# A change to a kernel

A Trainium2 kernel in Tile. Each change is traced through the code before it is run; then its result is given, and at the end why.

## The inputs

From the reference program:

~~~python
D_MODEL = 1024
BATCH = 1
SEQ = 1024
DEPTH = 1
GRID_W = 64
D_MIX = D_MODEL
ATTN_WIDTH = D_MIX // 2
REC_WIDTH = D_MIX - ATTN_WIDTH
HEAD_DIM = 128
N_Q_HEADS = ATTN_WIDTH // HEAD_DIM
N_KV_HEADS = 2
KV_GROUPS = N_Q_HEADS // N_KV_HEADS
ROPE_THETA = 10000.0
ROPE_AXIS_DIM = HEAD_DIM // 2
Q_BLOCK = 128
REC_HEAD_DIM = 128
N_REC_HEADS = REC_WIDTH // REC_HEAD_DIM
REC_CHUNK = 64
D_FF = 2816
EPS = 1e-6
IN_SPLITS = (N_Q_HEADS * HEAD_DIM,
             N_KV_HEADS * HEAD_DIM,
             N_KV_HEADS * HEAD_DIM,
             REC_WIDTH,
             REC_WIDTH,
             REC_WIDTH,
             REC_WIDTH,
             REC_WIDTH)
D_IN_MIX = 512 + 256 + 256 + 5 * 512
kernel_name = "hybrid_gqa_hgrn2_macaron_encoder"
_drawn_inputs = setup_inputs
def setup_inputs(seed: int = 0) -> dict:
    key = jax.random.key(seed)
    ks = jax.random.split(key, 16)
    nrm = lambda k, shape, s: jax.random.normal(k, shape, jnp.float32) * s
    gain = lambda k, shape: 1.0 + 0.02 * jax.random.normal(k, shape, jnp.float32)
    return {
        "x": nrm(ks[0], (BATCH, SEQ, D_MODEL), 1.0),
        "ffn1_norm": gain(ks[1], (DEPTH, D_MODEL)),
        "ffn1_w_in": nrm(ks[2], (DEPTH, D_MODEL, 2 * D_FF), D_MODEL ** -0.5),
        "ffn1_w_out": nrm(ks[3], (DEPTH, D_FF, D_MODEL), D_FF ** -0.5),
        "mix_norm": gain(ks[4], (DEPTH, D_MODEL)),
        "w_in_mix": nrm(ks[5], (DEPTH, D_MODEL, D_IN_MIX), D_MODEL ** -0.5),
        "attn_q_norm": gain(ks[6], (DEPTH, HEAD_DIM)),
        "attn_k_norm": gain(ks[7], (DEPTH, HEAD_DIM)),
        "attn_out_norm": gain(ks[8], (DEPTH, ATTN_WIDTH)),
        "rec_lb_logits": nrm(ks[9], (2, DEPTH + 1, REC_WIDTH), 0.5),
        "rec_out_norm": gain(ks[10], (DEPTH, REC_HEAD_DIM)),
        "w_out_mix": nrm(ks[11], (DEPTH, D_MIX, D_MODEL), D_MIX ** -0.5),
        "ffn2_norm": gain(ks[12], (DEPTH, D_MODEL)),
        "ffn2_w_in": nrm(ks[13], (DEPTH, D_MODEL, 2 * D_FF), D_MODEL ** -0.5),
        "ffn2_w_out": nrm(ks[14], (DEPTH, D_FF, D_MODEL), D_FF ** -0.5),
        "final_norm": gain(ks[15], (DEPTH, D_MODEL)),
    }
def setup_inputs(seed=0):
    import zlib
    import numpy as np
    out = dict(_drawn_inputs(seed))
    spreads = {}
    factors = {'ffn1_norm': 4.564,
     'attn_q_norm': 5.253,
     'attn_k_norm': 5.18,
     'attn_out_norm': 5.48,
     'rec_out_norm': 7.65,
     'ffn2_norm': 8.0,
     'final_norm': 2.865}
    for name, (base, spread) in spreads.items():
        noise = np.random.default_rng([zlib.crc32(name.encode()), seed]).standard_normal(out[name].shape)
        drawn = base * np.exp(spread * noise) if base else spread * noise
        out[name] = __import__('jax').numpy.asarray(drawn.astype(out[name].dtype))
    for name, factor in factors.items():
        out[name] = (out[name] * factor).astype(out[name].dtype)
    return out
~~~

## The kernel

This version passes the check below.

~~~python
from contextlib import ExitStack
from itertools import count
import numpy as np
import concourse.bacc as _bacc
import concourse.bass as bass
import concourse.tile as tile
from concourse import mybir
from concourse.bass_utils import run_bass_kernel_spmd as _run
from concourse.masks import make_identity
F32 = mybir.dt.float32
F32R = mybir.dt.float32r
I32 = mybir.dt.int32
U8 = mybir.dt.uint8
AF = mybir.ActivationFunctionType
ALU = mybir.AluOpType
AX = mybir.AxisListType
PSUM = bass.MemoryType.PSUM
P = 128
T = 1024
D = 1024
NT = T // P
NK = D // P
DFF = 2816
NF = DFF // P
HD = 128
NQ = 4
NKV = 2
NREC = 4
NCH = T // P
EPS = 1e-6
RS_SCALE = 2.0 ** -28
RS_MAGIC = 0x5F3759DF - (1 << 23) - (1 << 31)
WHOLE = (slice(0, D),)
HALVES = (slice(0, D // 2), slice(D // 2, D))
LEVELS = (1, 2, 4, 8, 16, 32, 64)
C_AQ, C_AK, C_AV = 0, 512, 768
C_RQ, C_RF, C_RB, C_RI, C_RG = 1024, 1536, 2048, 2560, 3072
class Trunk:
    def __init__(self, ctx, tc, io):
        self.tc, self.nc, self.io = tc, tc.nc, io
        nc = self.nc
        pool = lambda name, **kw: ctx.enter_context(tc.tile_pool(name=name, **kw))
        self.const = pool("const", bufs=1)
        self.gpool = pool("gains", bufs=1)
        self.hpool = pool("h", bufs=4)
        self.wpool = pool("w", bufs=3)
        self.stat = pool("stat", bufs=4)
        self.dpool = pool("scratch", bufs=1, space=bass.MemoryType.DRAM)
        self.ident = self.const.tile([P, P], F32, name="ident")
        make_identity(nc, self.ident)
        self.banks = {}
    def open_psum(self, ctx, prefix, **spec):
        for tag, (bufs, width) in spec.items():
            pool = ctx.enter_context(
                self.tc.tile_pool(name=f"{prefix}_{tag}", bufs=bufs, space=PSUM, reuse_waits="tile")
            )
            self.banks[tag] = (pool, width)
    def ps(self, name, tag="pp"):
        pool, width = self.banks[tag]
        return pool.tile([P, width], F32, name=name, tag=tag)
    def rstd(self, ss, n, width, tag):
        nc = self.nc
        work = self.stat.tile([P, 9, n], F32, name=f"rs_{tag}", tag=f"rs{n}")
        parts = iter(work[:, i, :] for i in range(9))
        v, t, w = next(parts), next(parts).bitcast(I32), next(parts)
        nc.vector.tensor_scalar(v, ss, RS_SCALE / width, RS_SCALE * EPS, ALU.mult, ALU.add)
        nc.vector.tensor_single_scalar(t, v.bitcast(I32), 1, op=ALU.logical_shift_right)
        nc.vector.tensor_scalar(w.bitcast(I32), t, -1, RS_MAGIC, ALU.mult, ALU.add)
        for c in (0.75, 3.0 * 2.0 ** -4, 3.0 * 2.0 ** -10):
            q, y = next(parts), next(parts)
            if n == 1:
                nc.vector.scalar_tensor_tensor(
                    out=q, in0=w, scalar=v, in1=w, op0=ALU.mult, op1=ALU.mult
                )
            else:
                nc.vector.tensor_mul(q, w, w)
                nc.vector.tensor_mul(q, q, v)
            nc.vector.scalar_tensor_tensor(
                out=y, in0=q, scalar=-c, in1=w, op0=ALU.add, op1=ALU.mult
            )
            w = y
        return w
    def split(self, hl, src, lo_engine=None):
        nc = self.nc
        nc.scalar.copy(hl[:, 0, :], src)
        (lo_engine or nc.vector).tensor_sub(hl[:, 1, :], src, hl[:, 0, :].bitcast(F32))
    def gain_row(self, name):
        g = self.gpool.tile([P, D], F32, name=f"g_{name}", tag="gain")
        self.nc.sync.dma_start(g, self.io[name].partition_broadcast(P))
        return g
    def new_h(self, name):
        return [
            [self.hpool.tile([P, NK, 512], F32R, name=f"{name}_{half}_{j}", tag="h") for j in range(2)]
            for half in range(2)
        ]
    def row_rstd(self, x, junk, name, parts=WHOLE):
        n = len(parts)
        ss = self.stat.tile([P, n], F32, name=f"ss_{name}", tag=f"ss{n}")
        for i, cols in enumerate(parts):
            self.nc.scalar.activation(
                junk[:, cols], x[:, cols], AF.Square, accum_out=ss[:, i : i + 1]
            )
        if n == 2:
            self.nc.vector.tensor_add(ss[:, 0:1], ss[:, 0:1], ss[:, 1:2])
        return self.rstd(ss[:, 0:1], 1, D, name)
    def norm_rows(self, x, gain, xn, name, parts=WHOLE, junk=None):
        r = self.row_rstd(x, xn if junk is None else junk, name, parts)
        for cols in parts:
            self.nc.vector.scalar_tensor_tensor(
                out=xn[:, cols], in0=x[:, cols], scalar=r, in1=gain[:, cols],
                op0=ALU.mult, op1=ALU.mult,
            )
    def rows_to_h(self, xn, h, t, name, tag="ph"):
        nc = self.nc
        width = self.banks[tag][1]
        half, c = divmod(t, 4)
        sl = slice(c * P, (c + 1) * P)
        for j in range(D // width):
            pt = self.ps(f"pt_{name}_{t}_{j}", tag)
            n = width // P
            for k in range(n):
                i = (j * n + k) * P
                nc.tensor.transpose(pt[:, k * P : (k + 1) * P], xn[:, i : i + P], self.ident)
            ptv = pt.rearrange("p (k t) -> p k t", t=P)
            hi, lo = (h[half][i][:, j * n : (j + 1) * n, sl] for i in range(2))
            nc.scalar.copy(hi, ptv)
            nc.vector.tensor_sub(lo, ptv, hi.bitcast(F32))
    def load_split(self, src, shape, name, pool=None, tag="whl", lo_engine=None):
        raw = self.wpool.tile([P, 1024], F32, name=f"raw_{name}", tag="raw")
        self.nc.sync.dma_start(raw.rearrange("p (a b) -> p a b", b=shape[1]), src)
        hl = (pool or self.wpool).tile([P, 2, 1024], F32R, name=f"hl_{name}", tag=tag)
        self.split(hl, raw, lo_engine)
        return hl
    def proj_T(self, out, hl, h, half, cols=slice(0, 512)):
        nc = self.nc
        for k in range(NK):
            ks = slice(k * P, (k + 1) * P)
            for i, (a, b) in enumerate(((0, 0), (0, 1), (1, 0))):
                nc.tensor.matmul(
                    out, hl[:, a, ks], h[half][b][:, k, cols],
                    start=(k == 0 and i == 0), stop=(k == NK - 1 and i == 2),
                )
    def ffn(self, name, x, h, pools, done, start=None, mid=None):
        nc, io = self.nc, self.io
        w_in = io[f"{name}_w_in"].rearrange("(k p) c -> p k c", p=P)
        w_out = io[f"{name}_w_out"]
        blocks = [[0, 1], [2, 3]] + [list(range(i, i + 3)) for i in range(4, NF, 3)]
        act, wo = {}, {}
        def up_load(f, where=None, **kw):
            return [
                self.load_split(
                    w_in[:, :, j * DFF + f * P : j * DFF + (f + 1) * P], (NK, P), f"{name}_in_{f}_{j}",
                    where() if where else None, **kw,
                )
                for j in range(2)
            ]
        turn = count()
        def out_pool():
            return pools[f"wo{next(turn) % 3}"]
        def early_pool():
            n = next(turn)
            return pools["wo2" if n == 2 else "w1"]
        def up_half(f, hl, half):
            pg = self.ps(f"{name}_pg_{f}_{half}")
            self.proj_T(pg[:, 0:512], hl[0], h, half)
            self.proj_T(pg[:, 512:1024], hl[1], h, half)
            gated(f, half, pg)
        def gated(f, half, pg):
            if half == 0:
                act[f] = pools["act"].tile([P, 2, T], F32R, name=f"{name}_act_{f}", tag="act")
            sg = pools["tmp"].tile([P, 512], F32, name=f"{name}_sg_{f}_{half}", tag="sg")
            nc.scalar.activation(sg, pg[:, 0:512], AF.Silu)
            nc.vector.tensor_mul(sg, sg, pg[:, 512:1024])
            self.split(act[f][:, :, half * 512 : (half + 1) * 512], sg, nc.gpsimd)
        def up_tile(f):
            hl = up_load(f)
            for half in range(2):
                up_half(f, hl, half)
        def load_out(f):
            src = w_out[f * P : (f + 1) * P, :].rearrange("p (a b) -> p a b", b=1024)
            wo[f] = self.load_split(src, (1, 1024), f"{name}_out_{f}", out_pool())
        def down(block, last):
            for t in range(NT):
                ts = slice(t * P, (t + 1) * P)
                py = self.ps(f"{name}_py_{block[0]}_{t}")
                for d in range(2):
                    ds = slice(d * 512, (d + 1) * 512)
                    for f in block:
                        for i, (a, b) in enumerate(((0, 0), (0, 1), (1, 0))):
                            nc.tensor.matmul(
                                py[:, ds], act[f][:, a, ts], wo[f][:, b, ds],
                                start=(f == block[0] and i == 0), stop=(f == block[-1] and i == 2),
                            )
                for cols in HALVES if last else WHOLE:
                    nc.vector.scalar_tensor_tensor(
                        out=x[t][:, cols], in0=py[:, cols], scalar=0.5, in1=x[t][:, cols],
                        op0=ALU.mult, op1=ALU.add,
                    )
                if last:
                    done(t)
            if last:
                done(NT)
        first, pg = {}, {}
        for half in range(2):
            for quarter in range(2):
                if start:
                    with self.tc.high_priority():
                        start(2 * half + quarter)
                for f in blocks[0]:
                    if half == 0 and quarter == 0:
                        where = out_pool if f == 0 else early_pool if "w1" in pools else None
                        first[f] = up_load(f, where, lo_engine=nc.gpsimd if start else None)
                    if quarter == 0:
                        pg[f] = self.ps(f"{name}_pg_{f}_{half}")
                    for j in range(2):
                        lo = j * 512 + quarter * 256
                        self.proj_T(
                            pg[f][:, lo : lo + 256], first[f][j], h, half,
                            slice(quarter * 256, (quarter + 1) * 256),
                        )
                    if quarter == 1:
                        gated(f, half, pg[f])
        for n, b in enumerate(blocks):
            for f in b:
                load_out(f)
            nxt = blocks[n + 1] if n + 1 < len(blocks) else []
            if nxt:
                up_tile(nxt[0])
            down(b, not nxt)
            for f in nxt[1:]:
                up_tile(f)
            if n == 1 and mid:
                mid()
    def vectors(self, tmp):
        nc, io = self.nc, self.io
        n_lb = 2 * 2 * NREC
        rows = tmp.tile([n_lb + NQ, P], F32, name="rows", tag="xn")
        nc.sync.dma_start(rows[:n_lb, :], io["rec_lb_logits"].rearrange("s j (h p) -> (s j h) p", p=P))
        nc.sync.dma_start(rows[n_lb:, :], io["attn_out_norm"].rearrange("(h p) -> h p", p=P))
        pt = self.ps("rows_T", "ph")
        n = n_lb + NQ
        nc.tensor.transpose(pt[:, :n], rows, self.ident[:n, :n])
        cols = self.const.tile([P, n], F32, name="cols")
        nc.vector.tensor_copy(cols, pt[:, :n])
        self.attn_gain = cols[:, n_lb:n]
        lg = cols[:, :n_lb].rearrange("p (s j h) -> p s j h", j=2, h=NREC)
        mx = self.const.tile([P, 2, 1, NREC], F32, name="lb_max")
        nc.vector.tensor_max(mx, lg[:, :, 0:1, :], lg[:, :, 1:2, :])
        e = self.const.tile([P, 2, 2, NREC], F32, name="lb_exp")
        for j in range(2):
            nc.vector.tensor_sub(e[:, :, j : j + 1, :], lg[:, :, j : j + 1, :], mx)
        nc.scalar.activation(e, e, AF.Exp)
        den = self.const.tile([P, 2, 1, NREC], F32, name="lb_den")
        nc.vector.tensor_add(den, e[:, :, 0:1, :], e[:, :, 1:2, :])
        nc.vector.reciprocal(den, den)
        self.lb = self.const.tile([P, 2, 1, NREC], F32, name="lb")
        nc.vector.tensor_mul(self.lb, e[:, :, 0:1, :], den)
        self.one_lb = self.const.tile([P, 2, 1, NREC], F32, name="one_lb")
        nc.vector.tensor_scalar(self.one_lb, self.lb, -1.0, 1.0, ALU.mult, ALU.add)
        self.masks = self.const.tile([P, len(LEVELS), P], U8, name="masks")
        mf = tmp.tile([P, len(LEVELS), P], F32, name="masks_f", tag="xn")
        nc.sync.dma_start(mf, io["level_masks"].rearrange("l s t -> s l t"))
        nc.vector.tensor_copy(self.masks, mf)
        self.ones = self.const.tile([P, 1], F32, name="ones")
        nc.vector.memset(self.ones, 1.0)
        self.small = {}
        for key in ("attn_q_norm", "attn_k_norm", "rec_out_norm"):
            g = self.const.tile([P, HD], F32, name=f"g_{key}")
            nc.sync.dma_start(g, io[key].partition_broadcast(P))
            self.small[key] = g
        gq = self.small["attn_q_norm"]
        nc.vector.tensor_scalar_mul(gq, gq, HD ** -0.5)
    def scratch(self, name, shape):
        return self.dpool.tile(list(shape), F32, name=f"d_{name}", tag=f"d_{name}")
    def natural(self, h, c0, name, evac):
        nc = self.nc
        w = self.io["w_in_mix"].rearrange("(k p) c -> p k c", p=P)
        hl = [
            self.load_split(w[:, 4 * j : 4 * j + 4, c0 : c0 + 256], (4, 256), f"{name}_w{j}")
            for j in range(2)
        ]
        for half in range(2):
            ps = self.ps(f"{name}_ps{half}").rearrange("p (t c) -> p t c", c=256)
            for tt in range(4):
                ts = slice(tt * P, (tt + 1) * P)
                for k in range(NK):
                    ws = slice((k % 4) * 256, (k % 4 + 1) * 256)
                    for i, (a, b) in enumerate(((0, 0), (0, 1), (1, 0))):
                        nc.tensor.matmul(
                            ps[:, tt, :], h[half][a][:, k, ts], hl[k // 4][:, b, ws],
                            start=(k == 0 and i == 0), stop=(k == NK - 1 and i == 2),
                        )
            evac(half, ps)
    def rec_proj(self, h, n, pools):
        nc = self.nc
        w = self.io["w_in_mix"].rearrange("(k p) c -> p k c", p=P)
        q = pools["q"].tile([P, T], F32, name=f"rq_{n}", tag="q")
        f = pools["f"].tile([P, 2, T], F32, name=f"rf_{n}", tag="f")
        for j, c in enumerate((C_RF, C_RB, C_RQ)):
            c += n * P
            hl = self.load_split(w[:, :, c : c + P], (NK, P), f"rec_w_{n}_{j}")
            ps = self.ps(f"rec_ps_{n}_{j}")
            for half in range(2):
                self.proj_T(ps[:, half * 512 : (half + 1) * 512], hl, h, half)
            if j == 2:
                nc.scalar.copy(q, ps)
            else:
                nc.scalar.activation(f[:, j, :], ps, AF.Sigmoid)
                nc.vector.tensor_scalar(
                    f[:, j, :], f[:, j, :], self.one_lb[:, j, :, n], self.lb[:, j, :, n],
                    ALU.mult, ALU.add,
                )
        return q, f
    def hgrn(self, n, q, f, v, pools, out):
        nc = self.nc
        ff, fb = (f[:, j, :].rearrange("p (b two) -> p b two", two=2) for j in range(2))
        qv = q.rearrange("p (b two) -> p b two", two=2)
        x = pools["x"].tile([P, 3, 2, T], F32, name=f"hx_{n}", tag="x")
        pair = lambda buf, kq: x[:, buf, kq, :].rearrange("p (b two) -> p b two", two=2)
        for fd, buf_even in ((ff, 0), (fb, 1)):
            for par in range(2):
                buf = buf_even if par == 0 else 1 - buf_even
                nc.scalar.activation(
                    pair(buf, 0)[:, :, par], fd[:, :, par], AF.Copy, bias=1.0, scale=-1.0
                )
                nc.vector.tensor_mul(
                    pair(1 - buf, 1)[:, :, par], fd[:, :, par], qv[:, :, par]
                )
        kd = pools["t4"].tile([P, T], F32, name=f"kd_{n}", tag="t4")
        nc.gpsimd.tensor_add(kd, x[:, 0, 0, :], x[:, 1, 0, :])
        pd = self.ps(f"diag_{n}", "ph")
        for c in range(NCH):
            cs = slice(c * P, (c + 1) * P)
            nc.tensor.matmul(pd[:, cs], kd[:, cs], q[:, cs], start=True, stop=True)
        a = pools["A"].tile([P, T], F32, name=f"A_{n}", tag="A")
        nc.scalar.copy(a, pd)
        av = a.rearrange("p (c t) -> p c t", t=P)
        tot, cur = f, 0
        rest = x[:, 1]
        for lv, hw in enumerate(LEVELS):
            now, nxt = x[:, cur], x[:, 2 - cur]
            pl = self.ps(f"lv_{n}_{hw}", "ph")
            for c in range(NCH):
                cs = slice(c * P, (c + 1) * P)
                nc.tensor.matmul(pl[:, cs], now[:, 0, cs], now[:, 1, cs], start=True, stop=True)
            last = hw == LEVELS[-1]
            nq = 2 if last else 4
            nb = T // (nq * hw)
            view = lambda z: z.rearrange("p k (b q h) -> p k b q h", q=nq, h=hw)
            nowv, nxtv, restv = view(now), view(nxt), view(rest)
            swap = slice(1, 2) if last else slice(1, 3)
            grp = lambda z: z[:, :, :, swap, :].rearrange("p k b q h -> p k b (q h)")
            nc.scalar.copy(grp(nxtv), grp(restv))
            tv = tot.rearrange("p d (b q) -> p d b q", q=nq)
            for qd in ((0, 1) if last else (0, 3, 1, 2)):
                dst = (nxtv if qd in (0, 3) else restv)[:, :, :, qd, :]
                src = nowv[:, :, :, qd, :]
                sib = tv[:, :, :, qd ^ 1 : (qd ^ 1) + 1]
                d0 = qd & 1
                if d0 and lv == 0:
                    for k in range(2):
                        nc.vector.tensor_mul(
                            dst[:, k], src[:, k], sib[:, 1 - k].broadcast_to([P, nb, hw])
                        )
                else:
                    nc.vector.tensor_mul(
                        dst, src, sib[:, d0 : d0 + 2].broadcast_to([P, 2, nb, hw])
                    )
            plv = pl.rearrange("p (c t) -> p c t", t=P)
            if last:
                for lo, hi in ((slice(0, hw), slice(hw, P)), (slice(hw, P), slice(0, hw))):
                    nc.scalar.copy(av[lo, :, hi], plv[lo, :, hi])
            else:
                nc.vector.copy_predicated(
                    av, self.masks[:, lv : lv + 1, :].broadcast_to([P, NCH, P]), plv
                )
            nt = T // (2 * hw)
            new = pools["tot"].tile([P, 3, nt], F32, name=f"tot_{n}_{hw}", tag=f"tot{lv % 2}")
            t2 = tot.rearrange("p d (b two) -> p d b two", two=2)
            if lv == 0:
                nc.vector.tensor_mul(new[:, 0:2, :], t2[:, :, :, 0], t2[:, :, :, 1])
                nc.scalar.copy(new[:, 2, :], new[:, 0, :])
            else:
                nc.vector.tensor_mul(new, t2[:, :, :, 0], t2[:, :, :, 1])
            tot, cur = new, 2 - cur
        fk_bq, bk_fq, dead = x[:, cur], rest, x[:, 2 - cur]
        kt = []
        for j, src in enumerate((fk_bq, bk_fq)):
            pt = self.ps(f"ktp_{n}_{j}", "ph")
            for c in range(NCH):
                cs = slice(c * P, (c + 1) * P)
                nc.tensor.transpose(pt[:, cs], src[:, 0, cs], self.ident)
            t = pools["t4"].tile([P, T], F32, name=f"kt_{n}_{j}", tag="t4")
            nc.scalar.copy(t, pt)
            kt.append(t)
        vs = v[:, :, n * HD : (n + 1) * HD]
        for j, order in enumerate((range(NCH - 1), range(NCH - 1, 0, -1))):
            pu = self.ps(f"U_{n}_{j}", "ph")
            prev = None
            for c in order:
                cs = slice(c * P, (c + 1) * P)
                nc.tensor.matmul(pu[:, cs], kt[j][:, cs], vs[:, c, :], start=True, stop=True)
            for c in order:
                cs = slice(c * P, (c + 1) * P)
                to = c + 1 if j == 0 else c - 1
                dst = dead[:, j, to * P : (to + 1) * P]
                if prev is None:
                    nc.vector.tensor_copy(dst, pu[:, cs])
                else:
                    nc.vector.scalar_tensor_tensor(
                        out=dst, in0=prev, scalar=tot[:, j, c : c + 1], in1=pu[:, cs],
                        op0=ALU.mult, op1=ALU.add,
                    )
                prev = dst
        po = self.ps(f"o_{n}", "ph")
        for c in range(NCH):
            cs = slice(c * P, (c + 1) * P)
            terms = [(a[:, cs], vs[:, c, :])]
            if c > 0:
                terms.append((bk_fq[:, 1, cs], dead[:, 0, cs]))
            if c < NCH - 1:
                terms.append((fk_bq[:, 1, cs], dead[:, 1, cs]))
            for i, (l, r) in enumerate(terms):
                nc.tensor.matmul(po[:, cs], l, r, start=(i == 0), stop=(i == len(terms) - 1))
        o = pools["t4"].tile([P, T], F32, name=f"on_{n}", tag="t4")
        self.head_norm(o, po, NCH, self.small["rec_out_norm"], f"rec{n}")
        nc.sync.dma_start(
            out.rearrange("(c p) e -> p c e", p=P), o.rearrange("p (c e) -> p c e", e=HD)
        )
    def head_norm(self, o, ps, n, gain, name):
        nc = self.nc
        nc.scalar.activation(o, ps, AF.Square)
        ov = o.rearrange("p (c e) -> p c e", e=HD)
        ss = self.stat.tile([P, n], F32, name=f"ss_{name}", tag="ss8")
        nc.vector.tensor_reduce(ss, ov, AX.X, ALU.add)
        r = self.rstd(ss, n, HD, name)
        nc.vector.tensor_mul(
            ov, ps.rearrange("p (c e) -> p c e", e=HD), r.unsqueeze(2).broadcast_to([P, n, HD])
        )
        nc.gpsimd.tensor_mul(ov, ov, gain.unsqueeze(1).broadcast_to([P, n, HD]))
    def mixer_in(self, h, pools, d):
        nc = self.nc
        v = pools["v"].tile([P, NCH, 512], F32, name="v_rec", tag="v")
        for c in range(2):
            nc_ = slice(c * 256, (c + 1) * 256)
            self.natural(
                h, C_RI + c * 256, f"ri{c}",
                lambda half, ps: nc.scalar.copy(v[:, half * 4 : half * 4 + 4, nc_], ps),
            )
        def roped(dst, gain, c0, name):
            def evac(half, ps):
                x, xs = (
                    pools["st"].tile([P, T], F32, name=f"{name}{half}_{i}", tag="st") for i in range(2)
                )
                rope = pools["rope"].tile([P, 2, 4, HD], F32, name=f"rope_{name}{half}", tag="rope")
                for j in range(2):
                    nc.sync.dma_start(
                        rope[:, j],
                        self.io["rope"][j][half * 512 : (half + 1) * 512, :].rearrange(
                            "(t p) e -> p t e", p=P
                        ),
                    )
                self.head_norm(x, ps.rearrange("p t c -> p (t c)"), 8, gain, f"{name}{half}")
                xv = x.rearrange("p (a two e) -> p a two e", two=2, e=32)
                sv = xs.rearrange("p (a two e) -> p a two e", two=2, e=32)
                for i in range(2):
                    nc.scalar.copy(sv[:, :, i, :], xv[:, :, 1 - i, :])
                shape = [P, 4, 2, HD]
                cos, sin = (rope[:, j].unsqueeze(2).broadcast_to(shape) for j in range(2))
                x4 = x.rearrange("p (t n e) -> p t n e", n=2, e=HD)
                s4 = xs.rearrange("p (t n e) -> p t n e", n=2, e=HD)
                nc.vector.tensor_mul(x4, x4, cos)
                nc.gpsimd.tensor_mul(s4, s4, sin)
                nc.vector.tensor_add(x, x, xs)
                for i in range(2):
                    tp = half * 2 + i
                    nc.sync.dma_start(
                        dst[tp][:, c0 : c0 + 256].rearrange("(t p) c -> p t c", p=P),
                        x[:, i * 512 : (i + 1) * 512].rearrange("p (t c) -> p t c", c=256),
                    )
            return evac
        def plain(dst, c0, func, name):
            def evac(half, ps):
                x = pools["st"].tile([P, 4, 256], F32, name=f"{name}{half}", tag="st")
                nc.scalar.activation(x, ps, func)
                nc.sync.dma_start(
                    dst[half][:, c0 : c0 + 256].rearrange("(t p) c -> p t c", p=P), x
                )
            return evac
        def aq(c):
            self.natural(h, C_AQ + c * 256, f"aq{c}",
                         roped(d["q"], self.small["attn_q_norm"], c * 256, f"aq{c}"))
        def ak():
            self.natural(h, C_AK, "ak", roped(d["k"], self.small["attn_k_norm"], 0, "ak"))
        def av():
            self.natural(h, C_AV, "av", plain(d["v"], 0, AF.Copy, "av"))
        def rg(c):
            self.natural(h, C_RG + c * 256, f"rg{c}", plain(d["g"], c * 256, AF.Silu, f"rg{c}"))
        fill = [[], [lambda: aq(0)], [lambda: aq(1)], [ak], [av, lambda: rg(0), lambda: rg(1)]]
        qf = self.rec_proj(h, 0, pools)
        for n in range(NREC):
            with self.tc.high_priority():
                self.hgrn(n, *qf, v, pools, d["rec"][n])
            if n + 1 < NREC:
                qf = self.rec_proj(h, n + 1, pools)
            for f in fill[n + 1]:
                f()
    def attention(self, d, pools, gain2, h2):
        nc, io = self.nc, self.io
        s4 = lambda name, tag: pools[tag].tile([P, 1024], F32, name=name, tag=tag)
        w_out = io["w_out_mix"]
        def out_units(r0, name, lo_engine):
            units = []
            for j in range(4):
                r = r0 + j * P
                src = w_out[r : r + P, :].rearrange("p (a b) -> p a b", b=1024)
                where = (pools["wo"], "wo") if j == 3 else (None, "whl")
                units.append(self.load_split(src, (1, 1024), f"{name}{j}", *where, lo_engine=lo_engine))
            return units
        kT = self.hpool.tile([P, 2, NKV, T], F32R, name="kT", tag="h")
        vt = self.hpool.tile([P, 2, 2, 1024], F32R, name="v_attn", tag="h")
        def k_tile(kv):
            raw = s4(f"kraw{kv}", "xn" if kv else "p")
            for tp in range(4):
                nc.sync.dma_start(
                    raw[:, tp * 256 : (tp + 1) * 256].rearrange("p (t e) -> p t e", e=HD),
                    d["k"][tp][:, kv * HD : (kv + 1) * HD].rearrange("(t p) e -> p t e", p=P),
                )
            pt = self.ps(f"kTp{kv}")
            for t in range(NT):
                nc.tensor.transpose(pt[:, t * P : (t + 1) * P], raw[:, t * P : (t + 1) * P], self.ident)
            self.split(kT[:, :, kv, :], pt)
        def v_tiles():
            for j in range(2):
                raw = s4(f"vraw{j}", "p")
                nc.sync.dma_start(
                    raw.rearrange("p (t c) -> p t c", c=256),
                    d["v"][j].rearrange("(t p) c -> p t c", p=P),
                )
                self.split(vt[:, j], raw)
        def q_tile(tp):
            raw = s4(f"qraw{tp}", "p")
            nc.sync.dma_start(
                raw.rearrange("p (t c) -> p t c", c=512), d["q"][tp].rearrange("(t p) c -> p t c", p=P)
            )
            pt = self.ps(f"qTp{tp}")
            for n in range(NQ):
                for tt in range(2):
                    o, i = n * 256 + tt * P, tt * 512 + n * P
                    nc.tensor.transpose(pt[:, o : o + P], raw[:, i : i + P], self.ident)
            qT = pools["qT"].tile([P, 2, 1024], F32R, name=f"qT{tp}", tag="qT")
            self.split(qT, pt)
            return qT
        def softmax(tp, n, tt, qT):
            kv = n // (NQ // NKV)
            nm = f"{tp}_{n}_{tt}"
            qs = slice(n * 256 + tt * P, n * 256 + (tt + 1) * P)
            ps = self.ps(f"s{nm}")
            for j in range(2):
                if j:
                    yield
                ks = slice(j * 512, (j + 1) * 512)
                for i, (a, b) in enumerate(((0, 0), (0, 1), (1, 0))):
                    nc.tensor.matmul(
                        ps[:, ks], qT[:, a, qs], kT[:, b, kv, ks], start=(i == 0), stop=(i == 2)
                    )
            neg_max = self.stat.tile([P, 1], F32, name=f"nmax{nm}", tag="nmax")
            nc.vector.tensor_reduce(neg_max, ps, AX.X, ALU.max, negate=True)
            p = s4(f"p{nm}", "p")
            den = self.stat.tile([P, 1], F32, name=f"den{nm}", tag="den")
            nc.scalar.activation(p, ps, AF.Exp, bias=neg_max, accum_out=den)
            rd = self.stat.tile([P, 1], F32, name=f"rd{nm}", tag="rd")
            nc.vector.reciprocal(rd, den)
            nc.gpsimd.tensor_scalar_mul(p[:, 0:512], p[:, 0:512], rd)
            nc.scalar.mul(p[:, 512:], p[:, 512:], rd)
            yield p
        def transposed(p, out, tp, n, tt, j):
            pt = self.ps(f"ptp{tp}_{n}_{tt}_{j}", "b")
            for t in range(4):
                i = (j * 4 + t) * P
                nc.tensor.transpose(pt[:, t * P : (t + 1) * P], p[:, i : i + P], self.ident)
            src = pt.rearrange("p (s t) -> p s t", t=P)
            hi, lo = (out[j][:, i, :, tt * P : (tt + 1) * P] for i in range(2))
            nc.scalar.copy(hi, src)
            nc.vector.tensor_sub(lo, src, hi.bitcast(F32))
        def values(tp, n, pT, oT, sq):
            kv = n // (NQ // NKV)
            ps = self.ps(f"pv{tp}_{n}", "b")[:, 0:256]
            for st in range(NT):
                j, i4 = divmod(st, 4)
                vs = slice(i4 * 256 + kv * HD, i4 * 256 + (kv + 1) * HD)
                for i, (a, b) in enumerate(((0, 0), (0, 1), (1, 0))):
                    nc.tensor.matmul(
                        ps, vt[:, j, a, vs], pT[j][:, b, i4, :],
                        start=(st == 0 and i == 0), stop=(st == NT - 1 and i == 2),
                    )
            g = self.attn_gain[:, n : n + 1]
            hi = oT[:, 0, n, :]
            nc.scalar.mul(hi, ps, g)
            nc.vector.scalar_tensor_tensor(
                out=oT[:, 1, n, :], in0=ps, scalar=g, in1=hi.bitcast(F32),
                op0=ALU.mult, op1=ALU.subtract,
            )
            if n == 0:
                nc.scalar.activation(sq, ps, AF.Square)
            else:
                s1 = pools["sq"].tile([P, 256], F32, name=f"sq{tp}_{n}", tag="sq")
                nc.scalar.activation(s1, ps, AF.Square)
                nc.gpsimd.tensor_add(sq, sq, s1)
        def project(lhs, units, name, evac):
            for dd in range(2):
                ds = slice(dd * 512, (dd + 1) * 512)
                py = self.ps(f"{name}_{dd}", "o")
                for n in range(4):
                    for i, (a, b) in enumerate(((0, 0), (0, 1), (1, 0))):
                        nc.tensor.matmul(
                            py, lhs(a, n), units[n][:, b, ds],
                            start=(n == 0 and i == 0), stop=(n == 3 and i == 2),
                        )
                evac(ds, py)
        def rec_out(t, units):
            sl = slice(t * P, (t + 1) * P)
            rg = s4(f"rg{t}", "rg")
            for n in range(NREC):
                nc.sync.dma_start(rg[:, n * HD : (n + 1) * HD], d["rec"][n][sl, :])
            hs = slice((t % 4) * P, (t % 4 + 1) * P)
            nc.sync.dma_start(rg[:, 512:], d["g"][t // 4][hs, :])
            x1 = s4(f"x1_{t}", "x1")
            nc.sync.dma_start(x1, d["x1"][t])
            nc.gpsimd.tensor_mul(rg[:, 0:512], rg[:, 0:512], rg[:, 512:])
            pt = self.ps(f"rT{t}", "o")
            for n in range(NREC):
                ns = slice(n * P, (n + 1) * P)
                nc.tensor.transpose(pt[:, ns], rg[:, ns], self.ident)
            rT = pools["rT"].tile([P, 2, 512], F32R, name=f"recT{t}", tag="rT")
            self.split(rT, pt)
            project(
                lambda a, n: rT[:, a, n * P : (n + 1) * P], units, f"py{t}",
                lambda ds, py: nc.vector.tensor_add(x1[:, ds], py, x1[:, ds]),
            )
            nc.sync.dma_start(d["x2"][t], x1)
        def attn_scale(tp, sq):
            pss = self.ps(f"oss{tp}", "o")
            for tt in range(2):
                nc.tensor.matmul(
                    pss[:, tt : tt + 1], sq[:, tt * P : (tt + 1) * P], self.ones, start=True, stop=True
                )
            return self.rstd(pss[:, 0:2], 2, NQ * HD, f"ao{tp}")
        def attn_out(tp, tt, oT, r, units):
            t = tp * 2 + tt
            x = s4(f"x2_{t}", "xs")
            nc.sync.dma_start(x, d["x2"][t])
            project(
                lambda a, n: oT[:, a, n, tt * P : (tt + 1) * P], units, f"pa{t}",
                lambda ds, py: nc.vector.scalar_tensor_tensor(
                    out=x[:, ds], in0=py, scalar=r[:, tt : tt + 1], in1=x[:, ds],
                    op0=ALU.mult, op1=ALU.add,
                ),
            )
            nc.sync.dma_start(d["x3"][t], x)
            return x
        def to_ffn(t, x, xn=None):
            if xn is None:
                xn = pools["xn"].tile([P, D], F32, name=f"xn_n2_{t}", tag="xn")
            self.norm_rows(x, gain2, xn, f"n2_{t}")
            return lambda: self.rows_to_h(xn, h2, t, "n2", "o")
        rec_units = out_units(NQ * HD, "wor", nc.vector)
        seq = [(tp, n, tt) for tp in range(4) for n in range(NQ) for tt in range(2)]
        qT, oT, sq, p, pT, scale = {}, {}, {}, {}, {}, {}
        units, late = None, []
        def stage_a(i):
            tp, n, tt = seq[i]
            if (n, tt) == (0, 0):
                oT[tp] = pools["oT"].tile([P, 2, NQ, 256], F32R, name=f"oT{tp}", tag="oT")
                sq[tp] = pools["sq"].tile([P, 256], F32, name=f"ssq{tp}", tag="ssq")
            return softmax(tp, n, tt, qT[tp])
        def finish_a(i, steps):
            for p[i] in steps:
                pass
        with self.tc.high_priority():
            k_tile(0)
            qT[0] = q_tile(0)
            finish_a(0, stage_a(0))
            v_tiles()
            finish_a(1, stage_a(1))
            k_tile(1)
        for i, (tp, n, tt) in enumerate(seq):
            if i + 2 < len(seq):
                if seq[i + 2][1:] == (0, 0):
                    qT[tp + 1] = q_tile(tp + 1)
                ahead = stage_a(i + 2)
                next(ahead)
            if tt == 0:
                pT[i] = [
                    pools["pt"].tile([P, 2, 4, 256], F32R, name=f"pT{tp}_{n}_{j}", tag="pt")
                    for j in range(2)
                ]
            pair = i - tt
            transposed(p[i], pT[pair], tp, n, tt, 0)
            if i + 2 < len(seq):
                finish_a(i + 2, ahead)
            transposed(p[i], pT[pair], tp, n, tt, 1)
            if tt == 1:
                values(tp, n, pT[pair], oT[tp], sq[tp])
            if i < NT:
                rec_out(i, rec_units)
            if i == NT:
                units = out_units(0, "woa", nc.vector)
            if tp > 0 and (n, tt) in ((1, 0), (1, 1)):
                if tt == 0:
                    scale[tp - 1] = attn_scale(tp - 1, sq[tp - 1])
                x = attn_out(tp - 1, tt, oT[tp - 1], scale[tp - 1], units)
                t = 2 * tp - 2 + tt
                if tp < 3:
                    to_ffn(t, x)()
                else:
                    late.append(x)
        scale[3] = attn_scale(3, sq[3])
        xn = pools["oT"].tile([P, 2, D], F32, name="xn_late", tag="oT")
        for t in (4, 6):
            if t == 6:
                late = [attn_out(3, tt, oT[3], scale[3], units) for tt in range(2)]
            for f in [to_ffn(t + tt, late[tt], xn[:, tt]) for tt in range(2)]:
                f()
def open_pools(ctx, tc, prefix, **spec):
    return {
        key: ctx.enter_context(tc.tile_pool(name=f"{prefix}_{key}", bufs=bufs, reuse_waits="tile"))
        for key, bufs in spec.items()
    }
def trunk_kernel(tc, io):
    nc = tc.nc
    with ExitStack() as ctx:
        k = Trunk(ctx, tc, io)
        k.open_psum(ctx, "all", pp=(2, 1024))
        rows = lambda a: [a[t * P : (t + 1) * P, :] for t in range(NT)]
        d = {key: rows(k.scratch(key, (T, D))) for key in ("x1", "x2", "x3")}
        d["rec"] = [k.scratch(f"rec{n}", (T, HD)) for n in range(NREC)]
        d["q"] = [k.scratch(f"q{i}", (256, 512)) for i in range(4)]
        d["k"] = [k.scratch(f"k{i}", (256, 256)) for i in range(4)]
        d["v"] = [k.scratch(f"v{i}", (512, 256)) for i in range(2)]
        d["g"] = [k.scratch(f"g{i}", (512, 512)) for i in range(2)]
        out, x_in = rows(io["out"]), rows(io["x"])
        ffn_spec = dict(act=4, x=8, xn=2, wo0=1, wo1=1, wo2=1, tmp=1)
        with ExitStack() as c1:
            pools = open_pools(c1, tc, "f1", **ffn_spec)
            k.open_psum(c1, "f1", ph=(2, 1024))
            gain = []
            h = k.new_h("h1")
            hm = k.new_h("hm")
            x = [pools["x"].tile([P, D], F32, name=f"x_{t}", tag="x") for t in range(NT)]
            gain_m = []
            def load_x(t0):
                for t in range(t0, t0 + 4):
                    nc.sync.dma_start(x[t], x_in[t])
                    if t == 0:
                        gain.append(k.gain_row("ffn1_norm"))
            def start(quarter):
                if quarter == 0:
                    load_x(0)
                for t in (2 * quarter, 2 * quarter + 1):
                    pool, tag = (pools["act"], "act") if quarter < 2 else (pools["xn"], "xn")
                    xn = pool.tile([P, D], F32, name=f"xn_n0_{t}", tag=tag)
                    k.norm_rows(x[t], gain[0], xn, f"n0_{t}")
                    k.rows_to_h(xn, h, t, "n0")
                if quarter == 0:
                    load_x(4)
            def mid():
                gain_m.append(k.gain_row("mix_norm"))
                k.vectors(pools["xn"])
            xns = {}
            def to_mixer(t):
                if t < NT:
                    nc.sync.dma_start(d["x1"][t], x[t])
                    xns[t] = pools["xn"].tile([P, D], F32, name=f"xn_n1_{t}", tag="xn")
                    k.norm_rows(x[t], gain_m[0], xns[t], f"n1_{t}", HALVES)
                if t > 0:
                    k.rows_to_h(xns[t - 1], hm, t - 1, "n1")
            k.ffn("ffn1", x, h, pools, to_mixer, start, mid)
        with ExitStack() as c2:
            pools = open_pools(c2, tc, "m1", st=2, t4=2, v=1, x=1, A=1, rope=1, tot=1, q=2, f=2)
            k.open_psum(c2, "m1", ph=(2, 1024))
            k.mixer_in(hm, pools, d)
        with ExitStack() as c3:
            pools = open_pools(
                c3, tc, "m2", pt=3, qT=1, oT=2, xs=2, wo=1, x1=1, rT=1, rg=2, xn=1, p=3, sq=1
            )
            k.open_psum(c3, "m2", b=(2, 512), o=(2, 512))
            gain2 = k.gain_row("ffn2_norm")
            h2 = k.new_h("h2")
            k.attention(d, pools, gain2, h2)
        with ExitStack() as c4:
            pools = open_pools(c4, tc, "f2", act=4, x=8, wo0=1, wo1=1, wo2=1, w1=1, tmp=1)
            k.open_psum(c4, "f2", ph=(2, 1024))
            gain3 = k.gain_row("final_norm")
            x = []
            for t in range(NT):
                xt = pools["x"].tile([P, D], F32, name=f"x3_{t}", tag="x")
                nc.sync.dma_start(xt, d["x3"][t])
                x.append(xt)
            def finish(t):
                if t == NT:
                    return
                parts = HALVES if t == NT - 1 else WHOLE
                junk = k.ps(f"junk_{t}", "ph")
                if t < NT - 2:
                    nc.scalar.mul(x[t], x[t], k.row_rstd(x[t], junk, f"fin_{t}"))
                    nc.gpsimd.tensor_mul(x[t], x[t], gain3)
                else:
                    k.norm_rows(x[t], gain3, x[t], f"fin_{t}", parts, junk)
                for cols in parts:
                    nc.sync.dma_start(out[t][:, cols], x[t][:, cols])
            k.ffn("ffn2", x, h2, pools, finish)
_INS = (
    "x", "ffn1_norm", "ffn1_w_in", "ffn1_w_out", "mix_norm", "w_in_mix", "attn_q_norm", "attn_k_norm",
    "attn_out_norm", "rec_lb_logits", "rec_out_norm", "w_out_mix", "ffn2_norm", "ffn2_w_in",
    "ffn2_w_out", "final_norm",
)
def shape_constants():
    f = np.float32
    t = np.arange(T)
    inv = f(10000.0) ** (-np.arange(0, 64, 2, dtype=f) / f(64))
    ar = (t // 64).astype(f)[:, None] * inv[None, :].astype(f)
    ac = (t % 64).astype(f)[:, None] * inv[None, :].astype(f)
    cos = np.concatenate([np.cos(ar), np.cos(ar), np.cos(ac), np.cos(ac)], axis=1)
    sin = np.concatenate([-np.sin(ar), np.sin(ar), -np.sin(ac), np.sin(ac)], axis=1)
    i = np.arange(P)
    masks = [
        ((i[:, None] // (2 * h)) == (i[None, :] // (2 * h))) & ((i[:, None] // h) != (i[None, :] // h))
        for h in LEVELS
    ]
    return {
        "rope": np.stack([cos, sin]).astype(f),
        "level_masks": np.stack(masks).astype(f),
    }
def layout(inputs):
    arrays = {}
    for name in _INS:
        a = np.asarray(inputs[name])
        arrays[name] = np.ascontiguousarray(a if name == "rec_lb_logits" else a[0])
    arrays.update(shape_constants())
    return arrays
def kernel(**inputs):
    nc = _bacc.Bacc("TRN2", target_bir_lowering=False, num_devices=1)
    arrays, io = {}, {}
    for name, a in layout(inputs).items():
        arrays[f"in_{name}"] = a
        io[name] = nc.dram_tensor(
            f"in_{name}", a.shape, mybir.dt.from_np(a.dtype), kind="ExternalInput"
        ).ap()
    io["out"] = nc.dram_tensor("out_x", (T, D), F32, kind="ExternalOutput").ap()
    with tile.TileContext(nc, schedule_with_timeline_sim=True) as tc:
        trunk_kernel(tc, io)
    r = _run(nc, [arrays], core_ids=[0])
    return r.results[0]["out_x"].reshape(1, T, D)
~~~

## The check

Each version is built for the chip and then run in the instruction-level simulator with its race detector on. The run must end, and the outputs must be finite and agree with the reference within bounds. A version can fail by a data race, a semaphore race, a deadlock, NaN or inf, wrong values, a read of memory that it has not written, or a refusal by the build. The simulator fills memory that was never written with NaN and refuses most reads of bytes that still belong to an earlier tile. Tile gives a tile its slot at its first write; tiles of one tag take their slots in the order in which the code first writes them, while other ready work may be reordered; a deadlock over slots is found when the kernel is built.

## Change 1, to the kernel above

~~~diff
--- before.py
+++ after.py
@@ -706,15 +706,15 @@
                 rec_out(i, rec_units)
             if i == NT:
                 units = out_units(0, "woa", nc.vector)
-            if tp > 0 and (n, tt) in ((1, 0), (1, 1)):
-                if tt == 0:
+            u = i % 8
+            if tp > 0 and u in (2, 3):
+                half = (2, 3).index(u)
+                if half == 0:
                     scale[tp - 1] = attn_scale(tp - 1, sq[tp - 1])
-                x = attn_out(tp - 1, tt, oT[tp - 1], scale[tp - 1], units)
-                t = 2 * tp - 2 + tt
-                if tp < 3:
-                    to_ffn(t, x)()
-                else:
-                    late.append(x)
+                late.append(attn_out(tp - 1, half, oT[tp - 1], scale[tp - 1], units))
+            if 0 < tp < 3 and u in (2, 3):
+                half = (2, 3).index(u)
+                to_ffn(2 * tp - 2 + half, late.pop(0))()
         scale[3] = attn_scale(3, sq[3])
         xn = pools["oT"].tile([P, 2, D], F32, name="xn_late", tag="oT")
         for t in (4, 6):
~~~

### Trace

1. The diff, in order. There is one hunk, inside the `for i, (tp, n, tt) in enumerate(seq)` loop of `attention`.
 - The guard `(n, tt) in ((1, 0), (1, 1))` becomes `u = i % 8` with `u in (2, 3)`. It touches no buffer.
 - `tt` becomes `half = (2, 3).index(u)` as the operand of `attn_out` and in the gate of `attn_scale`. It touches the PSUM tag `o`, the tag `xs`, the pool `stat`, `scale`, `oT`, `sq`, and the DRAM rows `d["x2"]` and `d["x3"]`.
 - The result of `attn_out` is always appended to `late`. A second `if` with `0 < tp < 3` pops it with `late.pop(0)` and passes it to `to_ffn`. It touches the tag `xn`, `h2` and `late`.

2. Does `u` name the same iterations as `(n, tt)`? The list is `seq = [(tp, n, tt) for tp in range(4) for n in range(NQ) for tt in range(2)]` with NQ = 4, so one `tp` covers 8 entries and i = 8*tp + 2*n + tt. Hence i % 8 = 2*n + tt. The value 2 is only (1, 0) and the value 3 is only (1, 1).
 - First trips: i = 0 to 7 have tp = 0. At i = 2 the guard `tp > 0` is false, before and after.
 - i = 10: (1, 1, 0), u = 2. i = 11: (1, 1, 1), u = 3.
 - Middle: i = 18 and 19 are (2, 1, 0) and (2, 1, 1).
 - Last: i = 26 and 27 are (3, 1, 0) and (3, 1, 1). i = 31 has u = 7 and does nothing.
 The sets of iterations are equal.

3. Is `half` equal to the old `tt`? `(2, 3).index(2)` is 0 where tt = 0, and `(2, 3).index(3)` is 1 where tt = 1. `if half == 0` therefore runs `attn_scale(tp - 1, sq[tp - 1])` at i = 10, 18 and 26, before the first `attn_out` that reads `scale[tp - 1]`. At i = 11, 19 and 27 the dictionary entry is already there. Both `oT` columns, `oT[:, a, n, tt * P : (tt + 1) * P]` inside `attn_out`, use that function's own parameter, which is passed 0 and then 1.

4. Could the new names break a closure or a later read? `u` and `half` are new locals of `attention`. The nested functions of `attention` that print a `half`-like name are none: `softmax`, `transposed`, `values`, `project`, `rec_out`, `attn_out` and `to_ffn` take their indices as parameters. `rows_to_h` computes its own `half, c = divmod(t, 4)`. The lambdas in `attn_out` capture the parameters `tt`, `r` and the local `x`, and are called at once by `project`. `units` keeps its name and `u` does not collide with it. The dropped locals `x` and `t` of the loop are not read after it: the tail assigns `for t in (4, 6)` itself, and `late[tt]` there uses the comprehension's variable.

5. The list `late` by hand. It starts as `[]` in `units, late = None, []`.
 - i = 10: append x2_0, giving length 1. The second `if` holds for tp = 1, half = 0, and calls `to_ffn(0, late.pop(0))()`. Length 0.
 - i = 11: t = 2*1 - 2 + 1 = 1, append x2_1, pop x2_1. Length 0.
 - i = 18, 19: t = 2 and 3, each popped on its own trip. Length 0.
 - i = 26, 27: tp = 3, append x2_4 and x2_5, and `0 < tp < 3` is false, so nothing is popped. Length 2.
 The tail reads `late[tt]` for `t + tt` = 4 and 5: x2_4 and x2_5, in order. For t = 6 it rebinds `late` to the rows of `attn_out(3, tt, ...)`. No row is lost or swapped.
 `pop(0)` never meets an empty list, since an append on the same trip comes before it.

6. Can the order of emitted instructions differ? Old trip: `attn_scale` (half 0 only), `attn_out`, `to_ffn`, `rows_to_h` through the returned lambda. New trip: `attn_scale`, `attn_out` inside the append, then `to_ffn` and its lambda in the second `if`. No instruction stands between the two `if` blocks, only Python list work. Arguments are evaluated before the append, so `attn_out` traces its DMA of `d["x2"][t]`, both `project` passes and the store to `d["x3"][t]` first, as it did.

7. Slots, tag by tag. `xs` has bufs=2. Its first writes are x2_0, x2_1, x2_2, x2_3, x2_4, x2_5 at i = 10, 11, 18, 19, 26, 27, then x2_6 and x2_7 in the tail. A release depends on a tile's accessors. x2_2 needs x2_0's slot, whose last reader is `norm_rows` of n2_0, traced at i = 10. x2_4 and x2_5 are held until the n2_4 and n2_5 norms in the tail's t = 4 pass, and those are traced before x2_6 is first written in the t = 6 pass. So no slot wait points at an instruction coming later in the code. A Python reference kept in `late` does not lengthen a slot's life; accesses do, and those are unchanged.
 `xn` has bufs=1: kraw1 from `k_tile(1)`, then xn_n2_0 to xn_n2_3, each read by `rows_to_h` before the next is written. `oT` has bufs=2: oT2's slot is taken by xn_late after the i = 26, 27 reads, while oT3 stays for the t = 6 pass.

8. PSUM. The tag `o` has bufs=2 at width 512. Its sequence at i = 10 is oss0, pa0_0, pa0_1, then two pt_n2_0 tiles of width 512, in that order before and after. `attn_scale` hands `pss[:, 0:2]` to `rstd`, whose first Vector instruction reads it, so that slot frees in time. Each is a whole bank, so tiles do not share a zero region. No accumulation flag was touched.

9. Data readiness. `attn_out(0, ...)` at i = 10 reads `oT[0]`, written by `values` at i = 1, 3, 5, 7, and `units`, assigned at i == NT = 8. The row `d["x2"][0]` was stored by `rec_out(0)` at i = 0; rows up to 7 are stored by i = 7. The Trainium skill (DMA: Bandwidth & Descriptors) says that only a completed semaphore orders a DMA read behind an earlier DMA write; here both sides are accesses to one traced DRAM tile, recorded in the same order as before, and no explicit semaphore appears in the code.

10. Shapes and legality. `late.pop(0)` yields the `[P, 1024]` tile that `to_ffn` took before. No operand, dtype or engine is new. `h2` columns come from t through `divmod(t, 4)`, with t running 0 to 7 once each.

11. Weighing. The hunk respells a guard and routes a tile through a list that drains on the same trip for tp = 1 and 2. The riskiest spot is the queue mixing rows between `to_ffn` calls and the tail; `if 0 < tp < 3 and u in (2, 3)` paired with the append just above closes it, leaving exactly x2_4 and x2_5. The traced instruction stream comes out the same, so a pass is forecast.

Verdict before the run: it passes the check (chance of passing: 98 in 100).

### Result

The version passed the check.

## Why change 1 passed

A near version read memory that it had not written, or went out of bounds:

~~~text
RuntimeError: Attempt to read data for sbuf tensor h2_0_0_8280 (id: 446) accessed memory that's potentially conflicting with
  - hm_1_0_129 (line 93, 
~~~

From that version to this one:

~~~diff
--- before.py
+++ after.py
@@ -707,13 +707,13 @@
             if i == NT:
                 units = out_units(0, "woa", nc.vector)
-            if tp > 0 and (n, tt) in ((1, 0), (2, 0)):
-                if tt == 0:
+            u = i % 8
+            if tp > 0 and u in (2, 3):
+                half = (2, 3).index(u)
+                if half == 0:
                     scale[tp - 1] = attn_scale(tp - 1, sq[tp - 1])
-                x = attn_out(tp - 1, tt, oT[tp - 1], scale[tp - 1], units)
-                t = 2 * tp - 2 + tt
-                if tp < 3:
-                    to_ffn(t, x)()
-                else:
-                    late.append(x)
+                late.append(attn_out(tp - 1, half, oT[tp - 1], scale[tp - 1], units))
+            if 0 < tp < 3 and u in (2, 3):
+                half = (2, 3).index(u)
+                to_ffn(2 * tp - 2 + half, late.pop(0))()
         scale[3] = attn_scale(3, sq[3])
         xn = pools["oT"].tile([P, 2, D], F32, name="xn_late", tag="oT")
~~~

The change could most easily have broken in which row each `attn_out` and `to_ffn` handles. With i = 8*tp + 2*n + tt, `u = i % 8` equals 2*n + tt, so `u in (2, 3)` picks exactly (1, 0) and (1, 1), and `half = (2, 3).index(u)` gives 0, then 1. Each block row t = 2*tp - 2 + half is therefore handled once. The append followed by `late.pop(0)` drains on the same trip for tp 1 and 2, and leaves rows 4 and 5 for the tail.

The near version guarded with `(n, tt) in ((1, 0), (2, 0))`. Both entries have tt = 0, so `attn_out(tp - 1, tt, ...)` and `t = 2 * tp - 2 + tt` handled rows 0, 0, 2, 2, 4, 4 in the loop, and rows 1, 3 and 5 never. The tail still writes the `h2` columns of row 5, from a second copy of row 4; nothing writes those of rows 1 and 3. `rows_to_h` then never wrote columns 128 to 255 and 384 to 511 of the `h2_0` tiles. `h2` shares the tag `h` with the `hm` tiles, so those bytes still belonged to the earlier tile. The message names that pair: a read of `h2_0_0_8280` conflicting with `hm_1_0_129`; the reader is likely the first ffn2 `proj_T` matmul. The rule, that most reads of bytes of an earlier tile are refused, is the checker's; the message shows such a refusal.

On a chip. No chip run of this version is shown, and a pass in the simulator leaves that open.

The trace in hindsight. The forecast was right. Steps 2, 3 and 5 decided it: same iterations, same half, and a list that drains in order. Recounted: guard trips 10, 11, 18, 19, 26, 27; `late` holds 0 after 19 and 2 after 27; rows 0 to 7 each reach `h2` once. Step 4 checks the nested functions for name clashes and the dropped locals `x` and `t` for later reads, which suffices. Step 9's ordering of the DRAM tile rests on Tile's tracking, as its words say, and the result settles it for the simulator. One sentence of step 7 is false as a general claim: "no slot wait points at an instruction coming later in the code". The tag `ssq` has bufs=1, and `values` first writes `sq[1]` at i = 9, while `attn_scale(0, sq[0])`, the last reader of that slot's earlier tile, is traced at i = 10; the same holds at i = 17 and 25. That wait was there before the change too, and it is no deadlock, since `attn_scale` does not depend on the blocked write and can be scheduled ahead of it.

To carry over. When a loop guard is respelled with a flat index, list the trips and the half each one passes, and check that every column block of the destination tile is written once, since a skipped block of a reused slot still holds the earlier tile's bytes.
